# A change to a kernel

A Trainium2 kernel in Tile. Each change is traced through the code before it is run; then its result is given, and at the end why.

## The inputs

From the reference program:

~~~python
D_MODEL = 1024
BATCH = 1
SEQ = 512
DEPTH = 1
D_PLE = 256
EPS = 1e-6
GLA_HEADS = 4
GLA_DK = 64
GLA_DV = 128
GLA_LOWRANK = 16
GLA_TAU = 16.0
GLA_CHUNK = 64
GLA_QK = GLA_HEADS * GLA_DK
GLA_V = GLA_HEADS * GLA_DV
CONV_WIDTH = D_MODEL // 2
CONV_K = 3
D_MIX = GLA_V + CONV_WIDTH
IN_SPLIT_SIZES = (GLA_QK, GLA_QK, GLA_V, GLA_V, GLA_LOWRANK, CONV_WIDTH, CONV_WIDTH, CONV_WIDTH)
D_IN = sum(IN_SPLIT_SIZES)
IN_SPLIT_POINTS = tuple(int(c) for c in np.cumsum(IN_SPLIT_SIZES)[:-1])
N_GROUPS = 4
EXPERTS_PER_GROUP = 4
N_EXPERTS = N_GROUPS * EXPERTS_PER_GROUP
TOP_K = 2
D_EXPERT = D_MODEL // 2
kernel_name = "hymba_gla_shortconv_hiermoe_ple"
_drawn_inputs = setup_inputs
def setup_inputs(seed: int = 0) -> dict:
    key = jax.random.key(seed)
    ks = jax.random.split(key, 24)
    f32 = jnp.float32
    def nrm(k, shape, scale):
        return jax.random.normal(k, shape, f32) * scale
    def gain(k, shape):
        return 1.0 + 0.02 * jax.random.normal(k, shape, f32)
    L = DEPTH
    return {
        "x": nrm(ks[0], (BATCH, SEQ, D_MODEL), 1.0),
        "p": nrm(ks[1], (DEPTH, BATCH, SEQ, D_PLE), 1.0),
        "g_mix": gain(ks[2], (L, D_MODEL)),
        "w_in": nrm(ks[3], (L, D_MODEL, D_IN), D_MODEL ** -0.5),
        "w_gla_gate": nrm(ks[4], (L, GLA_LOWRANK, GLA_QK), GLA_LOWRANK ** -0.5),
        "b_gla_gate": nrm(ks[5], (L, GLA_QK), 0.1),
        "g_gla_out": gain(ks[6], (L, GLA_DV)),
        "w_conv": nrm(ks[7], (L, CONV_K, CONV_WIDTH), CONV_K ** -0.5),
        "w_out": nrm(ks[8], (L, D_MIX, D_MODEL), D_MIX ** -0.5),
        "g_moe": gain(ks[9], (L, D_MODEL)),
        "w_group": nrm(ks[10], (L, D_MODEL, N_GROUPS), D_MODEL ** -0.5),
        "b_group": nrm(ks[11], (L, N_GROUPS), 0.01),
        "w_router": nrm(ks[12], (L, D_MODEL, N_EXPERTS), D_MODEL ** -0.5),
        "b_router": nrm(ks[13], (L, N_EXPERTS), 0.01),
        "w_exp_gate": nrm(ks[14], (L, N_EXPERTS, D_MODEL, D_EXPERT), D_MODEL ** -0.5),
        "w_exp_up": nrm(ks[15], (L, N_EXPERTS, D_MODEL, D_EXPERT), D_MODEL ** -0.5),
        "w_exp_down": nrm(ks[16], (L, N_EXPERTS, D_EXPERT, D_MODEL), D_EXPERT ** -0.5),
        "g_ple": gain(ks[17], (L, D_MODEL)),
        "w_ple_gate": nrm(ks[18], (L, D_MODEL, D_MODEL), D_MODEL ** -0.5),
        "w_ple_proj": nrm(ks[19], (L, D_PLE, D_MODEL), D_PLE ** -0.5),
        "g_final": gain(ks[20], (D_MODEL,)),
    }
def setup_inputs(seed=0):
    import zlib
    import numpy as np
    out = dict(_drawn_inputs(seed))
    spreads = {}
    factors = {'b_gla_gate': 2.73,
     'g_gla_out': 5.081,
     'g_moe': 3.58,
     'b_group': 4.377,
     'b_router': 8.0,
     'g_ple': 8.0,
     'g_final': 2.952}
    for name, (base, spread) in spreads.items():
        noise = np.random.default_rng([zlib.crc32(name.encode()), seed]).standard_normal(out[name].shape)
        drawn = base * np.exp(spread * noise) if base else spread * noise
        out[name] = __import__('jax').numpy.asarray(drawn.astype(out[name].dtype))
    for name, factor in factors.items():
        out[name] = (out[name] * factor).astype(out[name].dtype)
    return out
~~~

## The kernel

This version passes the check below. Parts that the changes do not touch are left out, as marked.

~~~python
from contextlib import ExitStack
import concourse.bass as bass
import concourse.tile as tile
from concourse import mybir
from concourse.masks import make_identity
from concourse._compat import with_exitstack
F32 = mybir.dt.float32
F32R = mybir.dt.float32r
BF16 = mybir.dt.bfloat16
I32 = mybir.dt.int32
U8 = mybir.dt.uint8
AF = mybir.ActivationFunctionType
OP = mybir.AluOpType
AX = mybir.AxisListType
PSUM = bass.MemoryType.PSUM
P = 128
S = 512
D = 1024
NT = S // P
NK = D // P
NP = 2
DK = 64
DV = 128
RANK = 16
TAU = 16.0
NE = 16
NG = 4
EPG = 4
DE = 512
# ... lines 30 to 36 stand in the diff
CAPS = (6,) * 12 + (5,) * 4
def merged(main, side):
    done = 0
    for i, step in enumerate(main):
        step()
        while done < (i + 1) * len(side) // len(main):
            side[done]()
            done += 1
class Stream:
    def __init__(self, nc, pool, cap):
        self.nc, self.hl, self.cap, self.rest, self.held = nc, pool, cap, 0, []
        self.free, self.specs, self.loaded, self.ready, self.live = [], [], [], [], 0
    def add_slots(self, pool, n):
        self.free += [(pool, f"raw{i}") for i in range(n)]
        self.load()
    def add(self, src, r0, nk, c0, cn, c1=None, c1n=0, gain=None):
        self.specs.append((src, r0, nk, c0, cn, c1, c1n, gain))
    def slot(self, cols, dt=F32):
        at = self.free.pop(0)
        return at, at[0].tile([P, cols], dt, tag=at[1], name=at[1])
    def give(self, at):
        if len(self.held) < self.rest:
            self.held.append(at)
        else:
            while len(self.held) > self.rest:
                self.free.append(self.held.pop(0))
            self.free.append(at)
        self.load()
    def load(self, n=99, parts=1, eng=None):
        eng = eng or self.nc.sync
        while n and self.free and self.specs:
# ... lines 68 to 72 left out
            src, r0, nk, c0, cn, c1, c1n, gain = spec
            w = cn + c1n
            at, raw = self.slot(nk * w)
            v = raw.rearrange("p (k c) -> p k c", k=nk)
            rows = src[r0:r0 + nk * P, :].rearrange("(k p) c -> p k c", p=P)
            for i in range(parts):
                ks = slice(nk // parts * i, nk // parts * (i + 1))
                eng.dma_start(v[:, ks, :cn], rows[:, ks, c0:c0 + cn])
                if c1n:
                    eng.dma_start(v[:, ks, cn:], rows[:, ks, c1:c1 + c1n])
            self.loaded += [(raw, nk // 2, w, 0, None, gain), (raw, nk // 2, w, 1, at, gain)]
    def split(self, hi=None, lo=None, eng=None, later=False):
        eng = eng or self.nc.vector
        raw, n, w, i, at, gain = self.loaded.pop(0)
# ... lines 87 to 89 left out
        rw = raw[:, n * w * i:n * w * (i + 1)]
        los = []
        if gain is None:
            self.nc.scalar.copy(hi, rw)
            los.append(lambda: eng.tensor_sub(lo, rw, hi.bitcast(F32)))
        else:
            for j in range(n):
                c_, g_ = slice(j * w, (j + 1) * w), gain[:, n * i + j:n * i + j + 1]
                self.nc.scalar.activation(hi[:, c_], rw[:, c_], AF.Copy, scale=g_)
                los.append(lambda c_=c_, g_=g_: eng.scalar_tensor_tensor(
                    lo[:, c_], rw[:, c_], g_, hi[:, c_].bitcast(F32), op0=OP.mult, op1=OP.subtract))
        self.ready.append([(hi[:, j * w:(j + 1) * w], lo[:, j * w:(j + 1) * w]) for j in range(n)])
        def rest():
            for lo_ in los:
                lo_()
            if at is not None:
                self.give(at)
# ... lines 107 to 115 left out
    def take(self):
        if not self.ready:
            assert self.live < self.cap
            self.pump()
        return self.ready.pop(0)
# ... lines 121 to 123 left out
def hymba_layer(ctx, tc, x, p, g_mix, w_in, w_gla_gate, b_gla_gate, g_gla_out, w_conv, w_out,
# ... lines 125 to 129 left out
    ve, se, pe, ge, sy = nc.vector, nc.scalar, nc.tensor, nc.gpsimd, nc.sync
    ctx.enter_context(tc.manual_schedule())
    def pool(stack, name, bufs, **kw):
        return stack.enter_context(tc.tile_pool(name=name, bufs=bufs, **kw))
    consts = pool(ctx, "consts", 1)
    small = pool(ctx, "small", 4)
    ring = pool(ctx, "ring", 1)
    hlp = pool(ctx, "hlp", 6)
# ... lines 138 to 144 stand in the diff
    def aux_ps(name):
        return psa.tile([P, HALF], F32, tag="aux", name=name)
    def half(i):
        return slice(i * HALF, (i + 1) * HALF)
    def tok(t):
        return slice(t * P, (t + 1) * P)
    W = Stream(nc, hlp, 6)
    def add_columns(src, c0, c1=None, c1n=0, gain=None):
        for i in range(2):
            W.add(src, HALF * i, 4, c0, HALF, c1, c1n, gain if gain is None else gain[:, 4 * i:4 * i + 4])
    xt = [ring.tile([P, 2 * D], F32, tag=f"x{i}", name=f"xs{i}") for i in range(2)]
    def X(t):
        return xt[t // 2][:, (t % 2) * D:(t % 2 + 1) * D]
    ident = consts.tile([P, P], F32, name="ident")
    ones = consts.tile([P, P], F32, name="ones")
    neghalf = consts.tile([P, 1], F32, name="neghalf")
    epst = consts.tile([P, 1], F32, name="epst")
    gmoe = consts.tile([P, D], F32, name="gmoe")
    cst = consts.tile([P, 40], F32, name="cst")
    wr = consts.tile([P, NK, 20], F32, name="wr")
    brt = consts.tile([P, 20], F32, name="brt")
    lg = consts.tile([P, NT, 20], F32, name="lg")
    later = consts.tile([P, 5, 4, 4], U8, name="later")
    ohg = consts.tile([P, NT, NG], F32, name="ohg")
# ... lines 169 to 175 stand in the diff
    def make_routing():
        small_i = dict(allow_small_or_imprecise_dtypes=True)
        ge.iota(iota1, pattern=[[1, CAP]], base=1, channel_multiplier=0, **small_i)
        ge.iota(vals[:, :, :, 0], pattern=[[0, NT], [0, NE]], base=0, channel_multiplier=1, **small_i)
        ge.iota(vals[:, :, :, 1], pattern=[[P, NT], [0, NE]], base=-int(OUT_OF_RANGE), channel_multiplier=0, **small_i)
        ge.memset(onesb, 1.0)
        ge.affine_select(trib, onesb, pattern=[[1, P]], compare_op=OP.is_gt, fill=0.0, base=0, channel_multiplier=-1)
        ge.memset(later, 0.0)
        for j in range(4):
            ge.memset(later[:, :, j, j:], 1.0)
    def norm_rows(v, junk, name):
        s2 = small.tile([P, 2], F32, tag="s2", name="s2" + name)
        se.activation(junk[0], v[:, :HALF], AF.Square, scale=D ** -0.5, accum_out=s2[:, 0:1])
        ve.scalar_tensor_tensor(junk[1], v[:, HALF:], 1.0 / D, v[:, HALF:], op0=OP.mult, op1=OP.mult,
                                accum_out=s2[:, 1:2])
        m = small.tile([P, 1], F32, tag="ms", name="ms" + name)
        ve.scalar_tensor_tensor(m, s2[:, 0:1], EPS, s2[:, 1:2], op0=OP.add, op1=OP.add)
        r = small.tile([P, 1], F32, tag="rstd", name="rs" + name)
        ge.tensor_tensor(r, m, neghalf, op=OP.pow)
        return r
    def bcast(dst, vec, n, eng=ge):
# ... lines 197 to 200 left out
    mc = pool(mx, "mc", 1)
# ... lines 202 to 204 left out
    def t2k(name, dt=F32):
        return t2.tile([P, HALF], dt, tag="t2", name=name)
    def txk(name, dt=F32):
        return tx.tile([P, HALF], dt, tag="tx", name=name)
    hTh = hp.tile([P, NK, S], F32R, name="hTh")
    hTl = hp.tile([P, NK, S], F32R, name="hTl")
    gmix = cst[:, 0:8]
    add_columns(w_in, 512, 1536, 16, gain=gmix)
    for c0 in (0, 2064, 2576, 1024, 1552):
        add_columns(w_in, c0, gain=gmix)
    for ci in range(2):
        add_columns(w_out, HALF * ci)
    def load_x(t):
# ... lines 218 to 224 stand in the diff
        n = vec.shape[-1] // P
        eng.dma_start(rows[r0:r0 + n, :], vec[0].rearrange("(k p) -> k p", p=P))
    load_row(se, 0, g_mix)
    se.preload_act_table_set("natural_log_exp_and_others")
    W.free += [(ring, f"raw{i}") for i in range(3)]
    W.load(1, 2)
    load_x(1)
# ... lines 232 to 234 left out
    for r0, vec in ((8, b_gla_gate), (10, g_gla_out), (23, g_moe), (31, g_ple)):
        load_row(sy, r0, vec)
    sy.dma_start(rows[11:23, :], w_conv[0].rearrange("j (i p) -> (j i) p", p=P))
    sy.dma_start(wg, w_gla_gate[0])
    W.load()
    make_identity(nc, ident)
    ge.memset(neghalf, -0.5)
    ve.memset(ones, 1.0)
    ge.memset(epst, EPS)
    def small_loads():
        ge.dma_start(wr[:, :, 0:4], w_group[0].rearrange("(k p) c -> p k c", p=P))
        ge.dma_start(wr[:, :, 4:20], w_router[0].rearrange("(k p) c -> p k c", p=P))
        bcast(brt[:, 0:4], b_group[0], 4)
        bcast(brt[:, 4:20], b_router[0], 16)
        bcast(gmoe, g_moe[0], D)
    bgla, ggla, wcv = cst[:, 8:10], cst[:, 10:11], cst[:, 11:23]
    def make_cst(a, b_):
        pt = aux_ps(f"pt_rows{a}")
        pe.transpose(pt[:, :b_], rows[:b_, :], ident[:b_, :b_])
        ve.tensor_copy(cst[:, a:b_], pt[:, a:b_])
    def warm(n, pw):
        for _ in range(n):
            pe.matmul(pw[:, :P], ones, ones, start=True, stop=True)
    pw = mm_ps("pw")
    def fold_gain():
        for k in range(NK):
            ge.tensor_scalar(wr[:, k, :], wr[:, k, :], cst[:, 23 + k:24 + k], None, op0=OP.mult)
    xn, rin = {}, {}
    def norm_in(t):
        xn[t] = junk = [txk(f"xn{t}_{i}") for i in range(2)]
        rin[t] = norm_rows(X(t)[:, :], junk, f"mix{t}")
    def scale_in(t):
        junk, r = xn[t], rin[t]
        se.mul(junk[0], X(t)[:, half(0)], r)
        ve.tensor_scalar(junk[1], X(t)[:, half(1)], r, None, op0=OP.mult)
    def tr_in(t):
        for i in range(2):
            pk = aux_ps(f"pk{t}_{i}")
            for k in range(4):
                pe.transpose(pk[:, tok(k)], xn[t][i][:, tok(k)], ident)
            pv = pk.rearrange("p (k t) -> p k t", k=4)
            dh, dl = hTh[:, 4 * i:4 * i + 4, tok(t)], hTl[:, 4 * i:4 * i + 4, tok(t)]
            se.copy(dh, pv)
            ve.tensor_sub(dl, pv, dh.bitcast(F32))
    masks = {b: mc.tile([P, P // 2], U8, name=f"mask{b}") for b in (1, 2, 4, 8, 16, 32, 64)}
    cmask = txk("cmask").rearrange("p (c t) -> p c t", t=P)
    def make_masks():
        mi, mj, mxo, mgt = (txk(f"mi{i}", I32)[:, :P] for i in range(4))
        ge.iota(mi, pattern=[[0, P]], base=0, channel_multiplier=1)
        ge.iota(mj, pattern=[[1, P]], base=0, channel_multiplier=0)
        ve.tensor_tensor(mxo, mi, mj, op=OP.bitwise_xor)
        ve.tensor_tensor(mgt, mj, mi, op=OP.is_gt)
        ve.tensor_tensor(mxo, mxo, mgt, op=OP.mult)
        for b, m_ in masks.items():
            ve.tensor_scalar(m_.rearrange("p (n b) -> p n b", b=b),
                             mxo.rearrange("p (n u b) -> p n u b", u=2, b=b)[:, :, 1, :], float(b), None, op0=OP.is_ge)
        ge.memset(cmask, 1.0)
        ge.memset(cmask[:, :, 0:1], 0.0)
    vt = []
    aT = txk("aT")[:RANK, :]
    at_ = [mc.tile([P, RANK], F32, name=f"at{t}") for t in range(NT)]
    def va_mm(t, pp, ks):
        for k in ks:
            wh, wl = va[k]
            for n, (a, b_) in enumerate(((hTh, wh), (hTh, wl), (hTl, wh))):
                for i in range(2):
                    pe.matmul(pp[i][:, :264], a[:, k, tok(t)], b_[:, i * 264:(i + 1) * 264],
                              start=(k + n == 0), stop=(k == NK - 1 and n == 2))
# ... lines 303 to 310 left out
    pp = {}
# ... lines 312 to 353 left out
    def proj_steps(names, done):
        ws, dst = [], []
        def step(k):
# ... lines 357 to 360 left out
            wh, wl = ws[k]
# ... lines 362 to 383 left out
        se.activation(ab, pz, AF.Abs, bias=bgla[:, pr:pr + 1])
# ... lines 385 to 387 left out
        se.activation(ab, ab, AF.Exp, scale=-1.0)
        se.activation(ab, ab, AF.Ln, bias=ones[:, 0:1])
# ... lines 390 to 441 left out
    def scores(b, cc):
        R = qz[lv.index(b) % 2]
        pl = aux_ps(f"pl{b}_{cc}").rearrange("p (c h t) -> p c h t", c=2, t=64)
# ... lines 445 to 456 left out
        ge.tensor_tensor(qk[pr], qT[pr], kT[pr], op=OP.mult)
    def diag(cc):
        pd = aux_ps(f"pdg{cc}")
# ... lines 460 to 467 left out
        se.activation(e, cum[pr], AF.Exp, scale=1.0 / TAU)
# ... lines 469 to 472 left out
        se.activation(kdv, kdv, AF.Exp, scale=1.0 / TAU)
        kE.append(kdv)
    def state_mul(pr):
        e = qE[pr]
        El.append(mc.tile([P, NT], F32, name=f"el{pr}"))
# ... lines 478 to 488 left out
    to, po_ = [], {}
# ... lines 490 to 505 left out
    def state(c):
        pd = aux_ps(f"pd{c}")
# ... lines 508 to 523 left out
        se.activation(osq[c], pm, AF.Ln, scale=1.0 / DV, bias=epst)
        se.activation(osq[c], osq[c], AF.Exp, scale=-0.5)
    def o_out(c):
        ve.scalar_tensor_tensor(to[c], to[c], ggla, osq[c], op0=OP.mult, op1=OP.mult)
    gla = [lambda: (diag_mul(0), diag_mul(1), lev_sub(1)), lambda: (lev_sub(2), lev_exp(1)),
           lambda: (diag(0), lev_sub(4), lev_exp(2), lev_mul(1)), lambda: diag(1)]
    for j, b in enumerate(lv):
        def first(j=j, b=b):
# ... lines 532 to 552 left out
    def u_out(i, pj):
        cus.append(mw.tile([P, S + 2], F32, tag="cu", name=f"cu{i}", bufs=4))
# ... lines 555 to 562 left out
    def y_tiles():
        y01["c"] = ring.tile([P, 2 * D], F32R, tag="raw3", name="yc01")
        y01["g"] = ring.tile([P, 2 * D], F32R, tag="raw4", name="yg01")
        for n in "hl":
            yc23[n] = [t2k(f"yc23{n}{i}", F32R) for i in range(2)]
    def conv_dst(i, n):
        return (y01["c"][:, (n == "l") * D + 256 * i:(n == "l") * D + 256 * (i + 1)],
                yc23[n][i // 2][:, 256 * (i % 2):256 * (i % 2 + 1)])
    def b_lo(i):
        for j in range(2):
            hi, lo = conv_dst(i, "h")[j], conv_dst(i, "l")[j]
            ve.tensor_sub(lo, cT[i][:, 256 * j:256 * (j + 1)], hi.bitcast(F32))
            for t in range(2):
                yTh[4 + i, 2 * j + t], yTl[4 + i, 2 * j + t] = hi[:, tok(t)], lo[:, tok(t)]
# ... lines 577 to 584 left out
    sgs = []
    def g_out(i, pj):
        sgs.append(t2k(f"sg{i}"))
        se.activation(sgs[i], pj, AF.Silu)
    def gla_out(t):
        for i in range(4):
            tv = to[t][:, tok(2 * (i % 2) + i // 2)]
            ge.tensor_tensor(tv, tv, sgs[i][:, tok(t)], op=OP.mult)
    def gla_split(t):
        if t < 2:
            yh, yl = (y01["g"][:, (2 * t + n) * HALF:(2 * t + n + 1) * HALF] for n in range(2))
        else:
            yh, yl = (t2k(f"yg{t}{n}", F32R) for n in "hl")
        se.copy(yh, to[t])
        ve.tensor_sub(yl, to[t], yh.bitcast(F32))
        for i in range(4):
            j = 2 * (i % 2) + i // 2
            yTh[i, t], yTl[i, t] = yh[:, tok(j)], yl[:, tok(j)]
# ... lines 603 to 605 left out
    W.add(w_ple_proj[0], 0, 2, 0, D)
    add_columns(w_exp_gate[0, 0], 0)
    for e in range(NE):
# ... lines 609 to 611 left out
        if e + 1 < NE:
            add_columns(w_exp_gate[0, e + 1], 0)
        for ci in range(2):
            W.add(w_exp_down[0, e], 0, 4, HALF * ci, HALF)
    sy.dma_start(xd[S:], x[:P])
# ... lines 617 to 624 left out
    pin, pTt, pT, wp, prj_, prjs = [], [], [], [], {}, []
    hilo = []
    def keep(tiles, dt):
        tiles.append(W.slot(2 * D, dt))
    def read_p():
        at, pi = W.slot(NT * DPLE)
        pi = pi.rearrange("p (t c) -> p t c", t=NT)
        sy.dma_start(pi, p.rearrange("(t p) c -> p t c", p=P))
        pin.extend((at, pi))
    def p_tr(k):
        pv = pTt[0][1].rearrange("p (k t) -> p k t", k=4)
        pt = aux_ps(f"ppt{k}")
        for t in range(NT):
            pe.transpose(pt[:, tok(t)], pin[1][:, t, tok(k)], ident)
        hh, hl = pv[:, k], pv[:, 2 + k]
        se.copy(hh, pt)
        ve.tensor_sub(hl, pt, hh.bitcast(F32))
        pT.append((hh, hl))
# ... lines 643 to 659 stand in the diff
        t, ci = divmod(i, 2)
        prj_[t, ci] = prjs[t // 2][1][:, half(2 * (t % 2) + ci)]
        se.copy(prj_[t, ci], pps_[i])
    prj.close()
    ringb = pool(ctx, "ringb", 1, side="right", reuse_waits="tile")
    for i in range(2):
        for t in range(NT):
            sy.dma_start(X(t)[:, half(i)], x[tok(t), half(i)])
# ... lines 668 to 670 left out
    def out_proj(t, ci, at=()):
        at = dict(at)
        pp = mm_ps(f"wo{t}_{ci}")
        for k in range(NK):
            if k in at:
                at[k]()
            if t == 0 and k % 2 == 0:
                wo.extend(W.take())
            wh, wl = wo[8 * ci + k]
            for n, (a, b_) in enumerate(((yTh, wh), (yTh, wl), (yTl, wh))):
# ... lines 681 to 687 stand in the diff
            pe.transpose(pt[:, tok(k)], X(t)[:, i * HALF + k * P:i * HALF + (k + 1) * P], ident)
# ... lines 689 to 709 stand in the diff
            plog[t] = mm_ps(f"plog{t}")
        pl = plog[t]
# ... lines 712 to 718 stand in the diff
        gt = rtp.tile([P, 5, 4, 4], F32, tag="gt", name=f"gt{t}")
        geq = rtp.tile([P, 5, 4, 4], F32, tag="geq", name=f"geq{t}")
        ve.tensor_tensor(gt, one, two, op=OP.is_gt)
        ve.tensor_tensor(geq, one, two, op=OP.is_ge)
        ve.copy_predicated(gt, later, geq)
        won = rtp.tile([P, 5, 4], F32, tag="won", name=f"won{t}")
        ve.tensor_reduce(won, gt, axis=AX.X, op=OP.add)
        og = ohg[:, t, :]
        ve.tensor_scalar(og, won[:, 0, :], 3.5, None, op0=OP.is_gt)
        ogb = og[:, :, None].to_broadcast([P, NG, EPG])
        ve.scalar_tensor_tensor(Aa[:, t], won[:, 1:5, :], 2.5, ogb, op0=OP.is_gt, op1=OP.mult)
        ve.scalar_tensor_tensor(Af[:, t], won[:, 1:5, :], 3.5, ogb, op0=OP.is_gt, op1=OP.mult)
    def rank(t):
        pr_ = mm_ps(f"prank{t}")
        av = Aa.rearrange("p t g e -> p t (g e)")
        for u in range(t + 1):
            pe.matmul(pr_[:, :NE], trib if u == t else onesb, av[:, u], start=(u == 0), stop=(u == t))
        ve.scalar_tensor_tensor(key[:, t], pr_[:, :NE], 1.0, av[:, t], op0=OP.add, op1=OP.mult)
        for e in range(2):
            ve.tensor_scalar(oh01[e][:, t, :], iota1, key[:, t, e:e + 1], None, op0=OP.is_equal)
# ... lines 739 to 748 stand in the diff
        if c0 == 0:
            sv = small.tile([CAP, 1], F32, tag="sv", name="sv" + name)
            ve.tensor_reduce(sv, pi[:CAP, 0:2], axis=AX.X, op=OP.add)
            if fill:
                ve.tensor_scalar(toki[:, e:e + 1], sv, OUT_OF_RANGE, S - 1.0, op0=OP.add, op1=OP.min)
# ... lines 754 to 761 stand in the diff
        cmax = rtp.tile([P, 1], F32, name="cmax", bufs=1)
        ve.tensor_reduce(cmax, pcnt[:, :NE], axis=AX.X, op=OP.max)
        ve.tensor_copy(cmaxi, cmax)
    wt = []
    sec = rtp.tile([P, NT, NE], BF16, name="sec", bufs=1)
    def weights():
        gl, el = lg[:, :, 0:4], lg[:, :, 4:20]
        gm = rtp.tile([P, NT], F32, name="gm", bufs=1)
        ve.tensor_reduce(gm, gl, axis=AX.X, op=OP.max)
        d_ = rtp.tile([P, NT, 4], F32, name="d_", bufs=1)
        ve.tensor_tensor(d_, gl, gm[:, :, None].to_broadcast([P, NT, 4]), op=OP.subtract)
        se.activation(d_, d_, AF.Exp)
        m = [rtp.tile([P, NT], F32, name=f"m{i}", bufs=1) for i in range(2)]
        wt.extend((d_, m))
        wt.append(rtp.tile([P, 5, 4, 4], F32, tag="gt", name="c_").rearrange("p a b c -> p (a b c)")[:, :NT * NE].rearrange("p (t e) -> p t e", t=NT))
        s_ = rtp.tile([P, 5, 4, 4], F32, tag="geq", name="s_").rearrange("p a b c -> p (a b c)")[:, :NT * NE].rearrange("p (t e) -> p t e", t=NT)
        wt.append(s_)
        for m_, a_ in zip(m, (Af.rearrange("p t g e -> p t (g e)"), sec)):
            ve.tensor_tensor(s_, el, a_, op=OP.mult)
# ... lines 781 to 786 stand in the diff
        ve.tensor_reduce(z_, d_, axis=AX.X, op=OP.add)
        ve.scalar_tensor_tensor(z_, m[1], 1.0, z_, op0=OP.add, op1=OP.mult)
        ve.reciprocal(cw[0], z_)
        ve.tensor_mul(cw[1], cw[0], m[1])
        for d2, a_, c2 in ((c_, Af.rearrange("p t g e -> p t (g e)"), cw[0]), (s_, sec, cw[1])):
            ve.tensor_tensor(d2, a_, c2[:, :, None].to_broadcast([P, NT, NE]), op=OP.mult)
        ve.tensor_tensor(c_, c_, s_, op=OP.add)
        for j in range(2, 5):
            ve.tensor_copy(vals[:, :, :, j], c_)
            if j < 4:
                ve.tensor_tensor(c_, c_, vals[:, :, :, j], op=OP.subtract)
    pps = [mm_ps(f"wo{t}_0") for t in range(NT)]
    for k in range(NK):
        if k % 2 == 0:
            wo.extend(W.take())
        wh, wl = wo[k]
        for t in range(NT):
            for n, (a, b_) in enumerate(((yTh, wh), (yTh, wl), (yTl, wh))):
                pe.matmul(pps[t], a[k, t], b_, start=(k + n == 0), stop=(k == NK - 1 and n == 2))
        if k % 2:
            W.done()
            W.pump()
    for t in range(NT):
# ... lines 810 to 820 stand in the diff
        if t == NT - 1:
            at[7] = lambda: logits(t, range(4))
        out_proj(t, 1, at)
        if t == 3:
            for u in range(2):
                sy.dma_start(xd[tok(u)], X(u))
        if t == 1:
            W.give((ring, "raw3"))
            W.give((ring, "raw4"))
        W.pump()
# ... lines 831 to 856 stand in the diff
    fullest()
    lo2 = W.split(later=True)
    lo1()
    mx.close()
    mo = pool(ctx, "mo", 1, reuse_waits="tile")
    rt = pool(ctx, "rt", 1, reuse_waits="tile")
    moe = ctx.enter_context(ExitStack())
    ohp = pool(moe, "ohp", 2, reuse_waits="tile")
    w2 = pool(moe, "w2", 3, reuse_waits="tile")
    xe = [mo.tile([P, D], F32, name=f"xe{i}") for i in range(2)]
    ye = [mo.tile([P, D], F32, name=f"ye{i}") for i in range(2)]
    def w2k(name, dt=F32):
        return w2.tile([P, HALF], dt, tag="w2", name=name)
    def one_hot(e, key, name, eng=ve):
        oh = ohp.tile([P, NT, CAP], BF16, tag="oh", name="oh" + name)
        for t in range(NT):
# ... lines 873 to 879 stand in the diff
        return t_[:, e:e + 1]
    def split_T(pt, name, n):
        hh, hl = (w2.tile([P, HALF if n > CAP else 4 * CAP], F32R, tag="xT", name=name + c_, bufs=10) for c_ in "hl")
        se.copy(hh[:, :4 * n], pt[:, :4 * n])
        ve.tensor_sub(hl[:, :4 * n], pt[:, :4 * n], hh[:, :4 * n].bitcast(F32))
        return [(hh[:, k * n:(k + 1) * n], hl[:, k * n:(k + 1) * n]) for k in range(4)]
    def transposed(src, name, n=CAP):
        pt = aux_ps("pt_" + name)
# ... lines 888 to 909 stand in the diff
            xh, xl = xT[k]
            for n, (a, b_) in enumerate(((xh, wh), (xh, wl), (xl, wh))):
                pe.matmul(dst, a, b_, start=(k + n == 0), stop=(k == nk - 1 and n == 2))
    def stream_mm(dst, xT, nk, then=(), ahead=True):
        then = dict(then)
        for h in range(nk // 2):
            mm3(dst, xT, W.take(), 2 * h, nk)
            W.done()
            if h in then:
                then[h]()
            if ahead:
                W.pump()
    def scatter(y_, idx):
        ge.indirect_dma_start(out=xd, out_offset=bass.IndirectOffsetOnAxis(ap=idx, axis=0), in_=y_, in_offset=None,
                              bounds_check=S + P - 1, oob_is_err=True, compute_op=OP.add)
    done = {0, 1}
# ... lines 926 to 932 stand in the diff
    def slots_oh(e):
        if e < NE and e not in oh:
            oh[e] = one_hot(e, key, f"{e}")
# ... lines 936 to 947 stand in the diff
        many = nc.values_load(cmaxi[0:1, 0:1], min_val=0, max_val=S)
        with tc.If(many > CAP, preferred_fallthrough_block=False):
# ... lines 950 to 956 stand in the diff
                    for k in range(xT.shape[-1] // CAP):
                        wk = wks[k % len(wks)]
                        sy.dma_start(wk, rows_[k * P:(k + 1) * P, c0:c0 + HALF])
                        pe.matmul(dst, xT[:, k * CAP:(k + 1) * CAP], wk, start=(k == 0),
                                  stop=(k == xT.shape[-1] // CAP - 1))
                def turned(dst, src):
                    pt = aux_ps("pt_v")
                    for k in range(4):
                        pe.transpose(pt[:, k * CAP:(k + 1) * CAP], src[:, tok(k)], ident[:CAP, :CAP])
# ... lines 966 to 977 stand in the diff
                        turned(xv[:, 4 * CAP * i:4 * CAP * (i + 1)], xr[:CAP, half(i)])
# ... lines 979 to 991 stand in the diff
    ohl = []
    def last_one_hot():
        ohl.append(w2.tile([P, 4 * CAP], F32, tag="xT", name="ohl", bufs=10))
        for t in range(NT):
            ve.tensor_scalar(ohl[0][:, t * CAP:(t + 1) * CAP], iota1, key[:, t, NE - 1:NE], None, op0=OP.is_equal)
    def last_one_hot_tr():
        pt = aux_ps("pt_ohl")
        for t in range(NT):
            pe.transpose(pt[:CAP, tok(t)], ohl[0][:, t * CAP:(t + 1) * CAP], ident)
        se.copy(ohT, pt[:CAP])
        a0, a1 = Af[:, :, NG - 1, EPG - 1], sec[:, :, NE - 1]
        c0 = rt.tile([P, NT], F32, name="cwl0")
        ve.tensor_mul(c0, cw[0], a0)
        ve.tensor_mul(cwl, cw[1], a1)
        ve.tensor_add(cwl, cwl, c0)
    def last_y(pd, ci):
        yh, yl = (yslot[0][1][:CAP, (2 * ci + i) * HALF:(2 * ci + i + 1) * HALF] for i in range(2))
        se.copy(yh, pd[:CAP])
        ylast.append((yh, yl))
        return lambda: ve.tensor_sub(yl, pd[:CAP], yh.bitcast(F32))
    def last_add(t, ci):
        pz = aux_ps(f"pz{t}_{ci}")
        for n, y_ in enumerate(ylast[ci]):
            pe.matmul(pz, ohT[:, tok(t)], y_, start=(n == 0), stop=(n == 1))
        x_ = X(t)[:, half(ci)]
        ve.scalar_tensor_tensor(x_, pz, cwl[:, t:t + 1], x_, op0=OP.mult, op1=OP.add)
    def read_x(t):
        if t % 2 == 0:
            xt[t // 2] = W.slot(2 * D)[1]
# ... lines 1021 to 1031 stand in the diff
        W.rest, W.cap = REST[e], CAPS[e]
        pus[e] = mm_ps(f"pu{e}")
        if e == 0:
            then = {0: lambda: (slots_mm(2), rows_of(2), slots_oh(3)), 1: lambda: x_tr(1, 0), 2: lambda: x_tr(1, 1),
                    3: lambda: (times_up(0), slots_mm(3), rows_of(3), slots_oh(4))}
        else:
            then = {3: lambda: (times_up(e), slots_oh(e + 4))}
        stream_mm(pus[e][:CAP], xTs[e], NK, then)
        pgs[e + 1] = mm_ps(f"pg{e + 1}")
        then = {1: lambda: h_tr(e), 3: lambda: silu(e + 1)}
        if e == NE - 2:
            then[3] = lambda: (silu(e + 1), se.preload_act_table_set("sigmoid_and_others"))
        stream_mm(pgs[e + 1][:CAP], xTs[e + 1], NK, then)
        for ci in range(2):
            pd = mm_ps(f"pd{e}_{ci}")
# ... lines 1047 to 1056 stand in the diff
    W.rest = 0
    W.cap = 6
    W.free += W.held
    W.held = []
    add_columns(w_ple_gate[0], 0, gain=cst[:, 31:39])
    W.specs[1:1] = [lambda: keep(yslot, F32R), lambda: read_x(0), lambda: read_x(1)]
    add_columns(w_ple_gate[0], HALF, gain=cst[:, 31:39])
    W.specs += [lambda: keep(hilo, F32R), lambda: keep(hilo, F32R), lambda: read_x(2), lambda: read_x(3)]
    W.specs.append(lambda: bcast(gmoe, g_final, D, sy))
    W.load()
    W.pump(2)
    pus[e] = mm_ps(f"pu{e}")
    stream_mm(pus[e][:CAP], xTs[e], NK, {3: lambda: times_up(e)}, ahead=False)
# ... lines 1070 to 1073 left out
    pds = [mm_ps(f"pd{e}_{ci}") for ci in range(2)]
    for ci in range(2):
        for h in range(2):
            mm3(pds[ci][:CAP], hTs[e], W.take(), 2 * h, 4)
# ... lines 1078 to 1083 left out
    def x2_tr(t, ci, later=False):
        pt = aux_ps(f"px2_{t}_{ci}")
        for k in range(4):
            pe.transpose(pt[:, tok(k)], X(t)[:, ci * HALF + k * P:ci * HALF + (k + 1) * P], ident)
        hh, hl = f2k(f"x2h{t}_{ci}", F32R), f2k(f"x2l{t}_{ci}", F32R)
        se.copy(hh, pt)
        x2T.setdefault(t, []).extend((hh[:, tok(k)], hl[:, tok(k)]) for k in range(4))
# ... lines 1091 to 1093 left out
    def norm_gate(t):
        junk = [(xe + ye)[t][:, half(i)] for i in range(2)]
        rp[t] = norm_rows(X(t)[:, :], junk, f"ple{t}")
    def gate(t, ci, at=()):
        at = dict(at)
        pg = mm_ps(f"pgate{t}_{ci}")
        for k in range(NK):
            if k in at:
                at[k]()
            mm3(pg, [None] * k + x2T[t][k:], wq[ci][k:k + 1], k, NK)
        sg = f2k(f"gate{t}_{ci}")
        se.activation(sg, pg, AF.Sigmoid, scale=rp[t])
        ve.tensor_mul(sg, sg, prj_[t, ci])
        x_ = X(t)[:, half(ci)]
        ve.tensor_add(x_, x_, sg)
    def final(t):
        j_ = (xe + ye)[t]
        r = norm_rows(X(t)[:, :], [j_[:, half(i)] for i in range(2)], f"fin{t}")
        for i in range(2):
            ve.scalar_tensor_tensor(j_[:, half(i)], X(t)[:, half(i)], r, gmoe[:, half(i)], op0=OP.mult, op1=OP.mult)
            sy.dma_start(out[tok(t), half(i)], j_[:, half(i)])
    wlo = [W.split(later=True)]
    ylo = last_y(pds[0], 0)
    wlo.append(W.split(later=True))
# ... lines 1118 to 1126 left out
    for h in range(2):
        wq[0] += W.take()
    def second():
        lo = x2_tr(0, 1, later=True)
        wlo = [W.split(later=True) for _ in range(2)]
# ... lines 1132 to 1148 left out
    for t in range(NT):
        n = t + 1
        at = [{}, {}]
# ... lines 1152 to 1165 left out
    xg, j_ = (xe + ye)[t - 1], (xe + ye)[t]
# ... lines 1167 to 1189 left out
    r = small.tile([P, 1], F32, tag="rstd", name="rs_last")
    ge.tensor_tensor(r, m, neghalf, op=OP.pow)
# ... lines 1192 to 1200 left out
def kernel(**inputs):
# ... lines 1202 to 1206 left out
    for name in _INS:
        a = _np.ascontiguousarray(inputs[name])
        arrays[f"in_{name}_dram"] = a
        args.append(nc.dram_tensor(f"in_{name}_dram", a.shape, mybir.dt.from_np(a.dtype), kind="ExternalInput").ap())
    for i, (shape, dtype) in enumerate(_OUTS):
        dt = mybir.dt.from_np(_np.dtype(dtype))
        args.append(nc.dram_tensor(f"out_{i}_dram", shape, dt, kind="ExternalOutput").ap())
# ... lines 1214 to 1217 left out
~~~

## The check

Each version is built for the chip and then run in the instruction-level simulator with its race detector on. The run must end, and the outputs must be finite and agree with the reference within bounds. A version can fail by a data race, a semaphore race, a deadlock, NaN or inf, wrong values, a read of memory that it has not written, or a refusal by the build. The simulator fills memory that was never written with NaN and refuses most reads of bytes that still belong to an earlier tile. Tile gives a tile its slot at its first write; tiles of one tag take their slots in the order in which the code first writes them, while other ready work may be reordered; a deadlock over slots is found when the kernel is built. The race detector takes semaphore waits and drains, with what follows from them, as order. Queue order serves between TensorE's matmuls and transposes, except in the row-tile case below; on another engine it does not order a compute instruction's write after an earlier compute instruction's read, whatever the distance. It also counts as data races, when nothing orders them, two engines on one PSUM bank and 32-partition quadrant, reads included; two matmuls from different row tiles of one tiling mode into one bank and quadrant; and two Pool instructions in which different Q7 cores both read or both write the same 16 partitions, the cores being counted from each operand's start partition. A wait on an engine's compute instruction covers its earlier compute instructions. Most reads of SBUF or PSUM bytes last written under another tensor's name are refused, padding included.

## Change 1, to the kernel above

~~~diff
--- before.py
+++ after.py
@@ -30,7 +30,7 @@
 DPLE = 256
 EPS = 1e-6
 OUT_OF_RANGE = 4096.0
-CAP = 96
+CAP = 48
 CH = 2112
 HALF = 512
 REST = (0,) * 8 + (2,) * 4 + (6,) * 4
@@ -138,7 +138,7 @@
     ps = pool(ctx, "ps", 4, space=PSUM)
     psa = pool(ctx, "psa", 4, space=PSUM)
     dram = pool(ctx, "dram", 1, space=bass.MemoryType.DRAM)
-    h2d = dram.tile([S, D], F32, name="h2d")
+    xgd = dram.tile([S, D], F32, name="xgd")
     xd = dram.tile([S + P, D], F32, name="xd")
     def mm_ps(name):
         return ps.tile([P, HALF], F32, tag="mm", name=name)
@@ -169,7 +169,7 @@
     Aa, Af = (consts.tile([P, NT, NG, EPG], BF16, name=f"A{i}") for i in range(2))
     key = consts.tile([P, NT, NE], F32, name="key")
     iota1 = consts.tile([P, CAP], BF16, name="iota1")
-    vals = consts.tile([P, NT, NE, 5], BF16, name="vals")
+    vals = consts.tile([P, NT, NE, 8], BF16, name="vals")
     onesb = consts.tile([P, P], BF16, name="onesb")
     trib = consts.tile([P, P], BF16, name="trib")
     rtp = pool(ctx, "rtp", 2)
@@ -218,7 +218,7 @@
         for i in range(2):
             sy.dma_start(X(t)[:, half(i)], x[tok(t), half(i)])
     load_x(0)
-    rows = mc.tile([P, P], F32, name="rows")
+    rows = t2k("rows")[:, :P]
     wg = mc.tile([RANK, 256], F32, name="wg")
     ve.memset(rows, 0.0)
     def load_row(eng, r0, vec):
@@ -643,17 +643,19 @@
         if k == 1:
             W.give(pin[0])
     pps_ = {}
-    def ple(i):
+    def ple(j):
+        i, k = divmod(j, 2)
         t, ci = divmod(i, 2)
-        if i == 0:
-            for _ in range(2):
-                wp.extend(W.take())
-        pps_[i] = pp = mm_ps(f"pp{t}_{ci}")
-        for k in range(2):
-            (xh, xl), (wh, wl) = pT[k], wp[k]
-            for n, (a, b_) in enumerate(((xh, wh), (xh, wl), (xl, wh))):
-                pe.matmul(pp, a[:, tok(t)], b_[:, half(ci)], start=(k + n == 0), stop=(k == 1 and n == 2))
-        if i == 7:
+        if j < 2:
+            wp.extend(W.take())
+        if k == 0:
+            pps_[i] = mm_ps(f"pp{t}_{ci}")
+        (xh, xl), (wh, wl) = pT[k], wp[k]
+        for n, (a, b_) in enumerate(((xh, wh), (xh, wl), (xl, wh))):
+            pe.matmul(pps_[i], a[:, tok(t)], b_[:, half(ci)], start=(k + n == 0), stop=(k == 1 and n == 2))
+        if k:
+            ple_out(i)
+        if j == 15:
             W.done(2)
             W.give(pTt[0][0])
     def ple_out(i):
@@ -681,7 +683,9 @@
                 pe.matmul(pp, a[k, t], b_, start=(k + n == 0), stop=(k == NK - 1 and n == 2))
         xv = X(t)[:, half(ci)]
         ve.tensor_add(xv, xv, pp)
-    x1T, h2, s2m, rs_moe = {}, {}, {}, {}
+    x1T, xg, s2m = {}, {}, {}
+    junk = [t2k(f"junk{i}") for i in range(2)]
+    rsm = rtp.tile([P, NT], F32, name="rsm", bufs=1)
     def x1_tr(t, i):
         pt = mm_ps(f"px_{t}_{i}")
         for k in range(4):
@@ -689,21 +693,21 @@
         x1T[t, i] = mw.tile([P, HALF], F32, tag="cu", name=f"x1T{t}{i}", bufs=4)
         se.copy(x1T[t, i], pt)
     def square0(t):
-        h2[t] = h2[0] if t == 3 else [t2k(f"h2_{t}_{i}") for i in range(2)]
         s2m[t] = small.tile([P, 2], F32, tag="s2", name=f"s2moe{t}")
-        se.activation(h2[t][0], X(t)[:, half(0)], AF.Square, scale=D ** -0.5, accum_out=s2m[t][:, 0:1])
+        se.activation(junk[0], X(t)[:, half(0)], AF.Square, scale=D ** -0.5, accum_out=s2m[t][:, 0:1])
     def square1(t):
         v = X(t)[:, half(1)]
-        ve.scalar_tensor_tensor(h2[t][1], v, 1.0 / D, v, op0=OP.mult, op1=OP.mult, accum_out=s2m[t][:, 1:2])
+        ve.scalar_tensor_tensor(junk[1], v, 1.0 / D, v, op0=OP.mult, op1=OP.mult, accum_out=s2m[t][:, 1:2])
         m = small.tile([P, 1], F32, tag="ms", name=f"msmoe{t}")
         ve.scalar_tensor_tensor(m, s2m[t][:, 0:1], EPS, s2m[t][:, 1:2], op0=OP.add, op1=OP.add)
-        rs_moe[t] = small.tile([P, 1], F32, tag="rstd", name=f"rsmoe{t}")
-        ge.tensor_tensor(rs_moe[t], m, neghalf, op=OP.pow)
-    def norm_moe(t):
-        for i in range(2):
-            ve.scalar_tensor_tensor(h2[t][i], X(t)[:, half(i)], rs_moe[t], gmoe[:, half(i)],
-                                    op0=OP.mult, op1=OP.mult)
-            sy.dma_start(h2d[tok(t), half(i)], h2[t][i])
+        ge.tensor_tensor(rsm[:, t:t + 1], m, neghalf, op=OP.pow)
+    def gained(t, i):
+        if t < 2:
+            xg[t, i] = t2k(f"xg{t}_{i}")
+        else:
+            xg[t, i] = xg[t - 2, i]
+        ve.tensor_mul(xg[t, i], X(t)[:, half(i)], gmoe[:, half(i)])
+        sy.dma_start(xgd[tok(t), half(i)], xg[t, i])
     plog = {}
     def logits(t, ks=range(NK)):
         if 0 in ks:
@@ -712,7 +716,7 @@
         for k in ks:
             pe.matmul(pl[:, :20], x1T[t, k // 4][:, tok(k % 4)], wr[:, k, :], start=(k == 0), stop=(k == NK - 1))
         if NK - 1 in ks:
-            ve.scalar_tensor_tensor(lg[:, t, :], pl[:, :20], rs_moe[t], brt, op0=OP.mult, op1=OP.add)
+            ve.scalar_tensor_tensor(lg[:, t, :], pl[:, :20], rsm[:, t:t + 1], brt, op0=OP.mult, op1=OP.add)
     def route(t):
         lv_ = lg[:, t, :].rearrange("p (s j) -> p s j", j=4)
         one, two = lv_[:, :, :, None].to_broadcast([P, 5, 4, 4]), lv_[:, :, None, :].to_broadcast([P, 5, 4, 4])
@@ -739,10 +743,10 @@
     oh01 = [rtp.tile([P, NT, CAP], BF16, name=f"oh{i}", bufs=1) for i in range(2)]
     toki = rtp.tile([CAP, NE], I32, name="toki", bufs=1)
     rowi = rtp.tile([CAP, NE], I32, name="rowi", bufs=1)
-    sw = rtp.tile([CAP, NE], F32, name="sw", bufs=1)
+    sw = rtp.tile([CAP, NE, 2], F32, name="sw", bufs=1)
     pslot = rtp.tile([P, 1], F32, name="pslot", bufs=1)
     ge.iota(pslot, pattern=[[0, 1]], base=S, channel_multiplier=1, allow_small_or_imprecise_dtypes=True)
-    def slots(e, oh, vals, toki, rowi, sw, name, c0=0, c1=5, fill=False):
+    def slots(e, oh, vals, toki, rowi, sw, name, c0=0, c1=8, fill=False):
         pi = aux_ps(f"pslot{name}_{c0}")
         for t in range(NT):
             pe.matmul(pi[:CAP, c0:c1], oh[:, t, :], vals[:, t, e, c0:c1], start=(t == 0), stop=(t == NT - 1))
@@ -754,8 +758,8 @@
             else:
                 ve.tensor_scalar(toki[:, e:e + 1], sv, OUT_OF_RANGE, None, op0=OP.add)
             ve.tensor_scalar(rowi[:, e:e + 1], sv, OUT_OF_RANGE, pslot[:CAP], op0=OP.add, op1=OP.min)
-        if c1 == 5:
-            ve.tensor_reduce(sw[:, e:e + 1], pi[:CAP, 2:5], axis=AX.X, op=OP.add)
+        if c1 == 8:
+            ve.tensor_reduce(sw[:, e], pi[:CAP, 2:8].rearrange("p (w j) -> p w j", j=3), axis=AX.X, op=OP.add)
     cmaxi = rtp.tile([P, 1], I32, name="cmaxi", bufs=1)
     cw = [rtp.tile([P, NT], F32, name=f"cw{i}", bufs=1) for i in range(2)]
     def fullest():
@@ -781,6 +785,13 @@
             ve.tensor_reduce(m_, s_, axis=AX.X, op=OP.add)
         ve.tensor_sub(m[1], m[1], m[0])
         se.activation(m[1], m[1], AF.Exp)
+    def norms():
+        r3 = rtp.tile([P, NT, 3], BF16, name="r3", bufs=1)
+        for j in range(3):
+            ve.tensor_copy(r3[:, :, j], rsm)
+            if j < 2:
+                ve.tensor_tensor(rsm, rsm, r3[:, :, j], op=OP.subtract)
+        ve.tensor_copy(vals[:, :, :, 5:8], r3[:, :, None, :].to_broadcast([P, NT, NE, 3]))
     def weights2():
         d_, m, c_, s_ = wt
         z_ = rtp.tile([P, NT], F32, name="z_", bufs=1)
@@ -810,11 +821,11 @@
         xv = X(t)[:, half(0)]
         ve.tensor_add(xv, xv, pps[t])
     for t in range(NT):
-        at = {1: lambda: (square0(t), x1_tr(t, 0))}
+        at = {1: lambda: (square0(t), x1_tr(t, 0), gained(t, 0))}
         if t:
             at[2] = lambda: (square1(t - 1), x1_tr(t - 1, 1))
             at[3] = lambda: logits(t - 1)
-            at[4] = lambda: (route(t - 1), norm_moe(t - 1))
+            at[4] = lambda: (route(t - 1), gained(t - 1, 1))
             at[6] = lambda: rank(t - 1)
         if t in (1, 2):
             at[5] = lambda: p_tr(t - 1)
@@ -831,26 +842,26 @@
     t = NT - 1
     W.done(4)
     lo0 = W.split(later=True)
+    ple(0)
     x1_tr(t, 1)
     square1(t)
-    lo0()
-    ple(0)
-    norm_moe(t)
+    gained(t, 1)
     for u in range(2, NT):
         sy.dma_start(xd[tok(u)], X(u))
+    lo0()
+    ple(1)
+    ple(2)
     logits(t, range(4, NK))
     lo1 = W.split(later=True)
-    ple(1)
-    ple_out(0)
-    ple(2)
+    for j in range(3, 6):
+        ple(j)
     route(t)
-    ple_out(1)
     rank(t)
+    ple(6)
+    for e in range(2):
+        slots(e, oh01[e], vals, toki, rowi, sw, f"{e}", 0, 2, fill=True)
     ve.tensor_tensor(sec, Aa.rearrange("p t g e -> p t (g e)"), Af.rearrange("p t g e -> p t (g e)"),
                      op=OP.subtract)
-    ple_out(2)
-    for e in range(2):
-        slots(e, oh01[e], vals, toki, rowi, sw, f"{e}", 0, 2, fill=True)
     pcnt = mm_ps("pcnt")
     for t in range(NT):
         pe.matmul(pcnt[:, :NE], onesb, Aa.rearrange("p t g e -> p t (g e)")[:, t], start=(t == 0), stop=(t == NT - 1))
@@ -873,7 +884,7 @@
             eng.tensor_scalar(oh[:, t, :], iota1, key[:, t, e:e + 1], None, op0=OP.is_equal)
         return oh
     def gather(x_, idx):
-        ge.indirect_dma_start(out=x_, out_offset=None, in_=h2d,
+        ge.indirect_dma_start(out=x_, out_offset=None, in_=xgd,
                               in_offset=bass.IndirectOffsetOnAxis(ap=idx, axis=0),
                               bounds_check=S - 1, oob_is_err=False)
     def col(t_, e):
@@ -888,22 +899,22 @@
         for k in range(4):
             pe.transpose(pt[:, k * n:(k + 1) * n], src[:n, tok(k)], ident[:n, :n])
         return split_T(pt, name, n)
-    for e in range(2):
-        gather(xe[e][:CAP], col(toki, e))
-    W.free += [(ring, f"x{i}") for i in range(2)]
+    x0 = ring.tile([P, 2 * D], F32, tag="x0", name="xe_0")
+    gather(x0[:CAP, :D], col(toki, 0))
+    gather(xe[1][:CAP], col(toki, 1))
+    W.free.append((ring, "x1"))
     W.load()
-    for i in range(3, 6):
-        ple(i)
+    for j in range(7, 11):
+        ple(j)
     weights()
-    for i in range(3, 6):
-        ple_out(i)
     se.preload_act_table_set("silu_and_others")
+    norms()
     lo2()
-    xT = transposed(xe[0][:, half(0)], "xT0a") + transposed(xe[0][:, half(1)], "xT0b")
-    for i in range(6, 8):
-        ple(i)
-        ple_out(i)
     weights2()
+    for j in range(11, 16):
+        ple(j)
+    xT = transposed(x0[:, half(0)], "xT0a") + transposed(x0[:, half(1)], "xT0b")
+    W.give((ring, "x0"))
     def mm3(dst, xT, ws, k0, nk):
         for i, (wh, wl) in enumerate(ws):
             k = k0 + i
@@ -926,7 +937,7 @@
     xTs, hTs, sgs, pgs, pus = {0: xT}, {}, {}, {}, {}
     def silu(e):
         sgs[e] = w2k(f"sg{e}")
-        se.activation(sgs[e][:CAP], pgs[e][:CAP], AF.Silu)
+        se.activation(sgs[e][:CAP], pgs[e][:CAP], AF.Silu, scale=sw[:, e, 1:2])
     def x_tr(e, i):
         if e < NE:
             xTs.setdefault(e, []).extend(transposed(xe[e % 2][:, half(i)], f"xT{e}_{i}"))
@@ -936,12 +947,12 @@
     def slots_mm(e):
         if e < NE and e not in done:
             done.add(e)
-            slots(e, oh[e], vals, toki, rowi, sw, f"{e}")
+            slots(e, oh[e], vals, toki, rowi, sw, f"{e}", fill=(e < 4))
     def rows_of(e):
         if e < NE:
             gather(xe[e % 2][:CAP], col(toki, e))
     def times_up(e):
-        ve.tensor_mul(sgs[e][:CAP], sgs[e][:CAP], pus[e][:CAP])
+        ve.scalar_tensor_tensor(sgs[e][:CAP], pus[e][:CAP], sw[:, e, 1:2], sgs[e][:CAP], op0=OP.mult, op1=OP.mult)
     def h_tr(e):
         hTs[e] = transposed(sgs[e], f"hT{e}")
     def overflow(free_x):
@@ -950,7 +961,7 @@
             with tc.For_i(0, NE, 1) as ei:
                 ke = rt.tile([P, NT], F32, name="ke")
                 ve.tensor_copy(ke, key[:, :, bass.ds(ei, 1)].rearrange("p t o -> p (t o)"))
-                va_ = rt.tile([P, NT, 5], BF16, name="va_")
+                va_ = rt.tile([P, NT, 8], BF16, name="va_")
                 ve.tensor_copy(va_, vals[:, :, bass.ds(ei, 1), :].rearrange("p t o c -> p t (o c)"))
                 def product(dst, xT, w, c0, wks):
                     rows_ = w[0, bass.ds(ei, 1)].rearrange("o r c -> (o r) c")
@@ -966,12 +977,11 @@
                     ve.tensor_copy(dst, pt[:, :4 * CAP])
                 xr, xv, hv, yv = xe[free_x], ye[0][:, :8 * CAP], ye[0][:, :4 * CAP], ye[1][:CAP]
                 sv, wa, wb = xr[:CAP, :HALF], xr[:, HALF:], ye[0][:, HALF:]
-                for rep in range(1, -(-S // CAP)):
-                    kb = rt.tile([P, NT], F32, name="kb")
-                    ve.tensor_scalar(kb, ke, float(-CAP * rep), None, op0=OP.add)
+                with tc.For_i(1, -(-S // CAP), 1):
+                    ve.tensor_scalar(ke, ke, float(-CAP), None, op0=OP.add)
                     tk, rw = rt.tile([CAP, 1], I32, name="tk"), rt.tile([CAP, 1], I32, name="rw")
-                    wv = rt.tile([CAP, 1], F32, name="wv")
-                    slots(0, one_hot(0, kb[:, :, None], f"v{rep}"), va_[:, :, None, :], tk, rw, wv, f"v{rep}")
+                    wv = rt.tile([CAP, 1, 2], F32, name="wv")
+                    slots(0, one_hot(0, ke[:, :, None], "v"), va_[:, :, None, :], tk, rw, wv, "v")
                     ge.memset(xr, 0.0)
                     gather(xr[:CAP], tk)
                     for i in range(2):
@@ -979,13 +989,13 @@
                     pgv, puv = mm_ps("pgv"), mm_ps("puv")
                     product(pgv[:CAP], xv, w_exp_gate, 0, [wa])
                     product(puv[:CAP], xv, w_exp_up, 0, [wa])
-                    se.activation(sv, pgv[:CAP], AF.Silu)
-                    ve.tensor_mul(sv, sv, puv[:CAP])
+                    se.activation(sv, pgv[:CAP], AF.Silu, scale=wv[:, 0, 1:2])
+                    ve.scalar_tensor_tensor(sv, puv[:CAP], wv[:, 0, 1:2], sv, op0=OP.mult, op1=OP.mult)
                     turned(hv, sv)
                     for ci in range(2):
                         pdv = mm_ps("pdv")
                         product(pdv[:CAP], hv, w_exp_down, HALF * ci, [wa, wb])
-                        ve.tensor_scalar(yv[:, half(ci)], pdv[:CAP], wv, None, op0=OP.mult)
+                        ve.tensor_scalar(yv[:, half(ci)], pdv[:CAP], wv[:, 0, 0:1], None, op0=OP.mult)
                     scatter(yv, rw)
     ohT = rt.tile([CAP, S], F32R, name="ohT")
     cwl = rt.tile([P, NT], F32, name="cwl")
@@ -1021,11 +1031,12 @@
         sy.dma_start(X(t), xd[tok(t)])
     yslot = []
     ylast = []
+    def first_weights():
+        for e in range(2):
+            slots(e, oh01[e], vals, toki, rowi, sw, f"{e}", 2, 8)
     pgs[0] = mm_ps("pg0")
     W.pump(1)
-    stream_mm(pgs[0][:CAP], xTs[0], NK, {3: lambda: silu(0)})
-    for e in range(2):
-        slots(e, oh01[e], vals, toki, rowi, sw, f"{e}", 2, 5)
+    stream_mm(pgs[0][:CAP], xTs[0], NK, {2: first_weights, 3: lambda: silu(0)})
     overflow(0)
     oh = {2: one_hot(2, key, "2", ve)}
     for e in range(NE - 1):
@@ -1047,10 +1058,10 @@
             y_ = ye[e % 2][:CAP, half(ci)]
             if ci == 0:
                 first = last_one_hot if e == NE - 4 else lambda: slots_mm(e + 4)
-                then = {0: first, 1: lambda: se.activation(y_, pd[:CAP], AF.Copy, scale=sw[:, e:e + 1])}
+                then = {0: first, 1: lambda: se.activation(y_, pd[:CAP], AF.Copy, scale=sw[:, e, 0:1])}
             else:
                 then = {0: lambda: (x_tr(e + 2, 0), last_one_hot_tr() if e == NE - 4 else None),
-                        1: lambda: (se.activation(y_, pd[:CAP], AF.Copy, scale=sw[:, e:e + 1]), x_tr(e + 2, 1), rows_of(e + 4))}
+                        1: lambda: (se.activation(y_, pd[:CAP], AF.Copy, scale=sw[:, e, 0:1]), x_tr(e + 2, 1), rows_of(e + 4))}
             stream_mm(pd[:CAP], hTs[e], 4, then, ahead=(e < NE - 2 or ci == 0))
         scatter(ye[e % 2][:CAP], col(rowi, e))
     e = NE - 1
~~~

### Trace

1. The hunks in order.
- `CAP` 96 to 48; DRAM `h2d` becomes `xgd`; `vals` goes from 5 to 8 columns.
- `rows` moves from `mc` to tag t2.
- `ple` is cut into 16 half steps (PSUM tag mm, stream tiles `wp`).
- `h2`/`norm_moe` give way to `junk`, `gained`, `xg` (tag t2) and `rsm`.
- `slots` gets `c1=8`, and `sw` becomes [CAP, NE, 2]. `norms` fills columns 5:8.
- The tail after the projections is reordered. Expert 0's rows go to `x0`, ring tag x0.
- `silu`, `times_up` and the Copy scales take columns of `sw`; `fill=(e < 4)`.
- The overflow repeat becomes a `For_i`. `first_weights` runs inside the first stream.

2. Does CAP 48 lose tokens? 512 tokens times 2 choices over 16 experts is 64 on average, so `many > CAP` is certain and the overflow body runs. The main path covers key values 1 to 48. The loop covers 49 onward: ceil(512/48) = 11, so `For_i(1, 11, 1)` makes 10 trips. Trip 1: `ke` = key - 48, matched with iota1 1..48, keys 49..96. Trip 5 covers 241..288. Trip 10 covers 481..528. `ke` is recopied for each `ei`. Unselected tokens have key 0 and go negative, matching nothing. All values are small integers, exact in the fp32 `ke` and the bf16 `iota1`. Coverage is complete.

3. Scratch in the overflow body. `xv = ye[0][:, :384]`, `hv = ye[0][:, :192]`, `wb = ye[0][:, 512:]`: disjoint at 48. `wa = xr[:, 512:]` is filled by DMA after both `turned` calls read xr. `sv = xr[:48, :512]` does not meet wa. `product` runs 384/48 = 8 blocks, then 192/48 = 4, which match 1024 and 512 rows. `ge.memset(xr, 0.0)` precedes the gather, so an index 4096 that is skipped leaves zeros. Row indices of empty slots are min(4096, 512+p), distinct, and below 640. The weight there is 0, so zero is added.

4. Is the loop-carried `ke` ordered? It is read and written on VectorE at the head of each trip, and read by `one_hot` on the same engine. Tile tracks these within a trip, and a For_i back edge drains all engines. The tiles `tk`, `rw`, `wv`, yv and xd likewise cross an edge only behind that barrier. `ei` remains usable inside the inner loop for `bass.ds`. Ordered.

5. Mathematics of the deferred norm. Gathered rows are x·g. `pgs` is then the gate product without r; `Silu(scale * pg)` with scale r is right. `times_up` computes (pu·r)·silu, right. VectorE reads only one PSUM tensor there, `pus`; `sw[:, e, 1:2]` is an fp32 pointer scalar in SBUF. ScalarE takes a per-partition scale. The overflow body uses `wv[:, 0, 1:2]` the same way, and 0:1 for the output weight.

6. Who writes `vals` 5:8 before its read? `norms` splits `rsm` three times into bf16 and subtracts, all in fp32, then broadcasts r3 to [P,4,16,3]. `rsm` has four columns, from `square1(0..3)`, and its earlier readers in `logits` precede. The first readers of 5:8 are `first_weights` at h = 2 of the first stream, after `norms` and `weights2`; `silu(0)` follows at h = 3. The early `slots(..., 0, 2)` reads only 0:2. For `sw`, `pi[:CAP, 2:8]` viewed w=2, j=3 sums 2:5 and 5:8. Experts 2 and up run the full slots: expert 15 at e = 11, while `last_one_hot` stands at e = 12. Written in time.

7. Does dropping `xe[0]` from expert 0 expose unwritten rows? Expert 2 is now the first main-path gather into `xe[0]`. An unfilled slot would be skipped, leaving NaN if nothing had written it. `fill=(e < 4)` clamps its index to 511, so all 48 rows land. Expert 1 fills `xe[1]` the same way; later experts may keep old finite rows, which r = 0 and weight 0 cancel. `x0[:CAP, :D]` is fully gathered and `transposed` reads only `src[:48]`, columns 0:1024. This closes.

8. Ring tag x0: does the new tile overwrite live X(0), X(1)? Their last readers, the transposes, squares, gains and `sy.dma_start(xd[tok(u)], X(u))` at t = 3, are all earlier in the code, and Tile makes the gather wait. `W.give((ring, "x0"))` comes after both transposes, and `rest` is 0 there, so the slot returns to the stream. Only x1 is offered earlier.

9. `ple` order. i, k = divmod(j, 2): j=0 takes wp[0], j=1 takes wp[1]; each half of the two-row spec gives one entry. Could `ple(0)` read a lo whose `lo0()` is delayed? At that time four second-half w_out pieces were live and the loop's `W.pump()` calls fill up to cap 6, so two pieces stand ready and `lo0` would be a later one. The body of `pump` is left out; on that reckoning `ple(0)` does not touch it. `lo0()` also precedes `ple(1)`. Calls: 0, 1, 2, 3-5, 6, 7-10, 11-15: all 16 once. j = 15 gives pTt after its last matmul.

10. PSUM tag mm, 4 slots, near there: plog3, the open pp, px_3_1, and a last output product that ends with its add. Later prank and pcnt stand beside pp3, three at most. No accumulation is held with a fourth that waits on it. Each tile has its own bank, so start=True in one does not clear another's bits.

11. Tag t2. New tiles are junk (2) and xg (4), six in all, as the six h2 tiles were. First writes run junk0, xg0_0, xg1_0, junk1, xg0_1, xg1_1. The new ones stay live longer. yc23 and yg for t = 2, 3 hold eight more. The buffer count is left out. Should xg1_1 need a yg slot, its release hangs on the out_proj(2) matmuls. `rows` is first in the tag and its readers, in `make_cst`, come early. No printed line shows a cycle.

12. `gained(t, 0)` reads half 0 after its add; `gained(t-1, 1)` at k = 4 follows out_proj(t-1, 1). t = 3 reuses xg[1, i], whose DMA read Tile waits for. All eight xgd pieces are issued before the gathers. `gmoe` is replaced only near the end. Growth is small: vals +384 bytes, while CAP tiles shrink.

13. Forecast: the riskiest new access is the gather of expert 2 into never-filled `xe[0]`, closed by `fill=(e < 4)`; next is the certain overflow loop, whose coverage and scratch work out. What remains open is the unseen t2 buffer count. A pass is expected.

Verdict before the run: it passes the check (chance of passing: 77 in 100).

### Result

The version passed the check.

## Why change 1 passed

A near version read memory that it had not written, or went out of bounds:

~~~text
RuntimeError: Attempt to read data for sbuf tensor sw_1740 (id: 213) accessed memory that's uninitialized
~~~

From that version to this one:

~~~diff
--- before.py
+++ after.py
@@ -219,5 +219,5 @@
             sy.dma_start(X(t)[:, half(i)], x[tok(t), half(i)])
     load_x(0)
-    rows = mc.tile([P, P], F32, name="rows")
+    rows = t2k("rows")[:, :P]
     wg = mc.tile([RANK, 256], F32, name="wg")
     ve.memset(rows, 0.0)
@@ -909,11 +909,11 @@
     weights()
     se.preload_act_table_set("silu_and_others")
+    norms()
     lo2()
-    norms()
+    weights2()
     for j in range(11, 16):
         ple(j)
     xT = transposed(x0[:, half(0)], "xT0a") + transposed(x0[:, half(1)], "xT0b")
     W.give((ring, "x0"))
-    weights2()
     def mm3(dst, xT, ws, k0, nk):
         for i, (wh, wl) in enumerate(ws):
@@ -1032,9 +1032,10 @@
     yslot = []
     ylast = []
+    def first_weights():
+        for e in range(2):
+            slots(e, oh01[e], vals, toki, rowi, sw, f"{e}", 2, 8)
     pgs[0] = mm_ps("pg0")
     W.pump(1)
-    stream_mm(pgs[0][:CAP], xTs[0], NK, {3: lambda: silu(0)})
-    for e in range(2):
-        slots(e, oh01[e], vals, toki, rowi, sw, f"{e}", 2, 8)
+    stream_mm(pgs[0][:CAP], xTs[0], NK, {2: first_weights, 3: lambda: silu(0)})
     overflow(0)
     oh = {2: one_hot(2, key, "2", ve)}
~~~

Deferring the norm makes the first activation depend on a slot sum. `silu(0)` now reads `scale=sw[:, e, 1:2]`, and `sw` is written only in `slots`, under `if c1 == 8:`. The early calls for experts 0 and 1 end at column 2, so they leave `sw` untouched.

The passing line is `stream_mm(pgs[0][:CAP], xTs[0], NK, {2: first_weights, 3: lambda: silu(0)})`. With `NK` = 8 the loop has h = 0 to 3. At h = 2 `first_weights` runs `slots(..., 2, 8)` for both experts and writes `sw[:, 0]` and `sw[:, 1]`; at h = 3 `silu(0)` reads `sw[:, 0, 1:2]`. `vals` is complete by then, since `norms()` and `weights2()` come before the stream.

The near version had `{3: lambda: silu(0)}` and its `for e in range(2): slots(..., 2, 8)` loop after the stream. No earlier line writes `sw`, so the read met bytes never written. The message names `sw_1740` as uninitialized, which fits; it does not name the reading instruction, so `silu(0)` is the likely one. The rule comes from the message and the check: memory must be written before it is read. Tile orders accesses to the same bytes as the code issues them and cannot bring a later write of `sw` ahead of this read.

On a chip. No chip run of this version is shown, and a pass in the simulator leaves that open.

The trace in hindsight. The forecast was right. Step 6 decided it: `first_weights` at h = 2, `silu(0)` at h = 3.

Step 13 is false in "never-filled `xe[0]`". `overflow(0)` stands before the e = 0 stream that issues `rows_of(2)`. By step 2's own average of 64 against a `CAP` of 48 its branch runs, and `ge.memset(xr, 0.0)` writes all of `xe[0]`. For expert 2 the fill is then not what prevents the unwritten read in this run. Step 13 also ranks that gather above the `sw` read, where the near version broke.

Step 3 is false in "disjoint at 48": `xv` and `hv` both start at column 0 of `ye[0]` and share columns 0:192; only `wb` lies apart. The overlap is harmless, since `turned(hv, sv)` writes after both products have read `xv`, and the next trip rewrites `xv` first.

Step 9 rested on the unprinted `pump`, step 11 on the unprinted t2 buffer count. The pass settles both doubts for the build and the simulator.

To carry over. When a scale is deferred from the data into a per-slot operand, find the first instruction that now reads that operand and check that the call that writes it is issued earlier, counting callback steps inside a streamed loop.
